# A change to a kernel

A Trainium2 kernel in raw Bass for eight cores. Each change is traced through the code before it is run; then its result is given, and at the end why.

## The inputs

From the reference program:

~~~python
D_MODEL = 1024
BATCH = 1
SEQ = 512
DEPTH = 1
N_META = 16
EPS = 1e-6
NEG_INF = -1e30
FOX_HEADS = 8
FOX_HEAD_DIM = 64
FOX_BLOCK = 128
FOX_W = FOX_HEADS * FOX_HEAD_DIM
GDN_HEADS = 8
GDN_HEAD_DIM = 128
GDN_CHUNK = 64
GDN_CONV = 4
GDN_W = GDN_HEADS * GDN_HEAD_DIM
N_BRANCH = 2
D_FF = 2816
FFN_CONV = 3
IN_SIZES = [FOX_W, FOX_W, FOX_W, FOX_HEADS,
            GDN_W, GDN_W, GDN_W, GDN_HEADS, GDN_HEADS,
            GDN_W,
            N_BRANCH * D_MODEL]
D_IN = int(sum(IN_SIZES))
IN_SPLIT = [int(c) for c in np.cumsum(IN_SIZES)[:-1]]
kernel_name = "hybrid_fox_gdn_convffn_trunk"
_drawn_inputs = setup_inputs
def setup_inputs(seed: int = 0) -> dict:
    key = jax.random.key(seed)
    ks = jax.random.split(key, 20)
    f32 = jnp.float32
    def nrm(k, shape, scale):
        return jax.random.normal(k, shape, f32) * scale
    dt = jnp.exp(jax.random.uniform(ks[7], (DEPTH, GDN_HEADS), f32, np.log(1e-3), np.log(1e-1)))
    return {
        "x": nrm(ks[0], (BATCH, SEQ, D_MODEL), 1.0),
        "meta_tokens": nrm(ks[1], (N_META, D_MODEL), 1.0),
        "norm1_g": 1.0 + nrm(ks[2], (DEPTH, D_MODEL), 0.02),
        "w_in": nrm(ks[3], (DEPTH, D_MODEL, D_IN), D_MODEL ** -0.5),
        "fox_f_bias": 2.0 + nrm(ks[4], (DEPTH, FOX_HEADS), 0.5),
        "fox_q_norm_g": 1.0 + nrm(ks[5], (DEPTH, FOX_HEAD_DIM), 0.02),
        "fox_k_norm_g": 1.0 + nrm(ks[6], (DEPTH, FOX_HEAD_DIM), 0.02),
        "gdn_conv_w": nrm(ks[8], (DEPTH, GDN_CONV, 3 * GDN_W), GDN_CONV ** -0.5),
        "gdn_a_log": jnp.log(jax.random.uniform(ks[9], (DEPTH, GDN_HEADS), f32, 1.0, 16.0)),
        "gdn_dt_bias": jnp.log(jnp.expm1(dt)),
        "gdn_norm_g": 1.0 + nrm(ks[10], (DEPTH, GDN_HEAD_DIM), 0.02),
        "w_branch_a": nrm(ks[11], (DEPTH, FOX_W, D_MODEL), FOX_W ** -0.5),
        "w_branch_b": nrm(ks[12], (DEPTH, GDN_W, D_MODEL), GDN_W ** -0.5),
        "w_out": nrm(ks[13], (DEPTH, D_MODEL, D_MODEL), D_MODEL ** -0.5),
        "norm2_g": 1.0 + nrm(ks[14], (DEPTH, D_MODEL), 0.02),
        "w_up": nrm(ks[15], (DEPTH, D_MODEL, 2 * D_FF), D_MODEL ** -0.5),
        "ffn_conv_w": nrm(ks[16], (DEPTH, FFN_CONV, 2 * D_FF), FFN_CONV ** -0.5),
        "w_down": nrm(ks[17], (DEPTH, D_FF, D_MODEL), D_FF ** -0.5),
    }
def setup_inputs(seed=0):
    import zlib
    import numpy as np
    out = dict(_drawn_inputs(seed))
    spreads = {}
    factors = {'norm1_g': 4.06,
     'fox_q_norm_g': 8.0,
     'fox_k_norm_g': 8.0,
     'gdn_norm_g': 7.487,
     'norm2_g': 12.74}
    for name, (base, spread) in spreads.items():
        noise = np.random.default_rng([zlib.crc32(name.encode()), seed]).standard_normal(out[name].shape)
        drawn = base * np.exp(spread * noise) if base else spread * noise
        out[name] = __import__('jax').numpy.asarray(drawn.astype(out[name].dtype))
    for name, factor in factors.items():
        out[name] = (out[name] * factor).astype(out[name].dtype)
    return out
~~~

## The kernel

This version passes the check below. Parts that the changes do not touch are left out, as marked.

~~~python
from contextlib import ExitStack
import numpy as np
import concourse.bass as bass
import concourse.mybir as mybir
F32 = mybir.dt.float32
F32R = mybir.dt.float32r
ACT = mybir.ActivationFunctionType
ALU = mybir.AluOpType
AX = mybir.AxisListType
P = 128
CORES = 8
D = 1024
SEQ = 512
N_META = 16
L = SEQ + N_META
HL = L // 2
T = 88
NT = L // T
KD = D // P
EPS = 1e-6
FOX_HEADS, FOX_DIM = 8, 64
FOX_BLOCKS = FOX_HEADS * FOX_DIM // P
HEADS, DH = 8, 128
HH = HEADS // 2
# ... lines 25 to 27 left out
OUT_TOKENS = SEQ // CORES
OWN = OUT_TOKENS + FFN_TAPS - 1
# ... lines 30 to 37 left out
UNIT = KD * P
TP = 96
ITEM = HH * T
R_F, R_B, R_G, R_END = 0, 32, 64, 96
R_GRP = 32
R_BE, S_END = 96, 128
SELECTS = HEADS
TB = 32
# ... lines 46 to 51 left out
KV = ([("k", j) for j in range(HEADS)] + [("fk", b) for b in range(FOX_BLOCKS)]
# ... lines 53 to 59 left out
POST = ([("a", n) for n in range(A_UNITS)] + [("b", j) for j in range(KD)] + [("out", j) for j in range(KD)]
        + [("up", n) for n in range(2 * FF_BLOCKS)] + [("down", n) for n in range(FF_BLOCKS)])
RING = 6
# ... lines 63 to 148 left out
def unit_loads():
    loads = [(n % RING, [u]) for n, u in enumerate(UNITS[:-len(POST)])]
    sizes = [1] * RING + [V_UNITS, M_UNITS] + [LATE_UNITS] * len(LATE_PLACES)
    left, place = list(POST), 0
    while left:
        loads.append((place, left[:sizes[place]]))
        left = left[sizes[place]:]
        place = (place + 1) % len(sizes)
    return loads
LOADS = unit_loads()
PLACE = {u: (place, i) for place, units in LOADS for i, u in enumerate(units)}
LAST_THERE = [([[]] + [units for p, units in LOADS[:n] if p == place])[-1] for n, (place, _) in enumerate(LOADS)]
NTH_LOAD = {u: sum(p == place for p, _ in LOADS[:n + 1]) for n, (place, units) in enumerate(LOADS) for u in units}
MLP = [u for u in POST if u[0] in ("up", "down")]
UP_UNITS = sum(u[0] == "up" for u in MLP)
GROUP = 4 * P
GROUP_UNITS = KD * GROUP // UNIT
# ... lines 166 to 173 stand in the diff
    for name, w in widths:
# ... lines 175 to 181 stand in the diff
                              ("fq_gain", 1), ("fk_gain", 1),
                              ("gdn_taps", GDN_TAPS * 2 * HEADS), ("q_taps", GDN_TAPS * HEADS),
                              ("ffn_taps", FFN_TAPS * 2 * FF_BLOCKS)])
def build_trunk(nc, x_t, w_small, w_units, params, consts, selects, mask, tri, tri_solved, out_t):
    ctx = ExitStack()
    with ctx:
        def sb(scope, name, shape, dt=F32):
            return scope.enter_context(nc.sbuf_tensor(name, shape, dt))
        sems = {}
        def sem(name):
            if name not in sems:
                sems[name] = ctx.enter_context(nc.semaphore(name))
            return sems[name]
        cst = sb(ctx, "cst", [P, C_COLS])
        prm = sb(ctx, "prm", [P, P_COLS])
        ones = sb(ctx, "ones", [P, P])
# ... lines 198 to 201 left out
        own_sq_flat = sb(ctx, "own_sq", [P, HEADS * OWN + OWN_PAD])
# ... lines 203 to 207 left out
        with ExitStack() as mixing:
            tok = sb(mixing, "tok", [T, NT, S_END])
            a_coef = sb(mixing, "a_coef", [R_END, 2])
            g_end = sb(mixing, "g_end", [P, HEADS, NT])
            fq = sb(mixing, "fq", [P, FOX_BLOCKS, OWN])
            q_in = sb(mixing, "q_in", [P, HEADS, Q_IN])
            q = sb(mixing, "q", [P, HEADS, OWN])
            q_g = sb(mixing, "q_g", [P, HEADS, OWN])
# ... lines 216 to 224 stand in the diff
                x_in = sb(early, "x_in", [P, KD, L])
                sq = sb(early, "sq", [P, 2, L])
                root1 = sb(early, "root1", [P, L])
                h32 = sb(early, "h32", [P, 2, L])
# ... lines 229 to 235 left out
            with ExitStack() as window:
                h_hi = sb(window, "h_hi", [P, KD, L], F32R)
                h_lo = sb(window, "h_lo", [P, KD, L], F32R)
                w_hi = sb(window, "w_hi", [P, 2, UNIT], F32R)
                w_lo = sb(window, "w_lo", [P, 2, UNIT], F32R)
                conv_in = sb(window, "conv_in", [P, 2, GDN_TAPS - 1 + L])
                work = sb(window, "work", [P, 2, L])
# ... lines 243 to 265 left out
        ob_flat = sb(ctx, "ob", [P, HEADS * OWN + OWN_PAD])
        mixed_flat = sb(ctx, "mixed", [P, KD * OWN + OWN_PAD])
        x_res = sb(ctx, "x_res", [P, KD, OWN])
        h2 = sb(ctx, "h2", [P, KD, OWN])
        r_norm2 = sb(ctx, "r_norm2", [OWN, 1])
        ff_conv = sb(ctx, "ff_conv", [P, 2, 2 * GROUP_BLOCKS, OUT_TOKENS])
        ff_tap = sb(ctx, "ff_tap", [P, 2 * GROUP_BLOCKS, OUT_TOKENS])
# ... lines 273 to 278 stand in the diff
        y_low = sb(ctx, "y_low", [OUT_TOKENS, 2, D // 2])
        ff_u = sb(ctx, "ff_u", [P, FF_BLOCKS, OUT_TOKENS])
        ff_u_parts = sb(ctx, "ff_u_parts", [P, FF_BLOCKS, 2, OUT_TOKENS], F32R)
        mlp_lo = sb(ctx, "mlp_lo", [P, MLP_SLOTS, UNIT], F32R)
        ps = ctx.enter_context(nc.psum_tensor("ps", [P, 8, 512], F32))
        v_tok = v_mem[0:TP, :].rearrange("p (t c) -> p t c", t=NT)
        st = [m_mem[0:R_END, i * L:(i + 1) * L] for i in range(4)]
# ... lines 286 to 288 left out
        UNIT_PLACES = [ring[:, i, :] for i in range(RING)] + [v_mem[:, :], m_mem[:, :]]
# ... lines 290 to 292 left out
        own_sq, fox_o = blocks_of(own_sq_flat, HEADS), blocks_of(fox_o_flat, FOX_BLOCKS)
        fq_root = own_sq[:, FOX_BLOCKS:2 * FOX_BLOCKS, :]
        ob, mixed = (blocks_of(b, KD) for b in (ob_flat, mixed_flat))
        def const(name, rows=P, cols=P):
            return cst[0:rows, CONST[name]:CONST[name] + cols]
        def param(name, i=0, rows=P):
            return prm[0:rows, PARAM[name] + i:PARAM[name] + i + 1]
        def pair(a, rows=P):
            return ps[0:rows, 2 * a:2 * a + 2, 0:HL]
        SIDE = 3
# ... lines 303 to 308 left out
        def own_pair(a, rows=P):
            return ps[0:rows, 2 * a:2 * a + 2, 0:BANK_BLOCKS * OWN]
        def own_halves(ap):
            return ap.rearrange("p (h j) t -> p h (j t)", h=2)
        def flat(ap):
# ... lines 314 to 320 stand in the diff
            return UNIT_PLACES[place][:, at:at + P]
        def wait_loaded(engine, unit):
            engine.wait_ge(sem(f"w_loaded{PLACE[unit][0]}"), 16 * NTH_LOAD[unit])
        SIDE_READY, SIDE_FREE = sem("side_ready"), sem("side_free")
        TAKEN = [sem("taken0"), sem("taken1")]
        UNIT_USED = sem("unit_used")
        def group_blocks(g):
# ... lines 328 to 334 stand in the diff
        def input_low(engine, ops, k):
            engine.wait_ge(sem("n1_hi"), k + 1)
            ops.tensor_tensor(h_lo[:, k, :], h32[:, k % 2, :], h_hi[:, k, :].bitcast(F32), ALU.subtract
                              ).then_inc(sem(f"n1_lo{k % 2}"), 1)
        def taps_over_tokens(i):
            at = PARAM["q_taps"] + i * HEADS
            return prm[:, at:at + HEADS].unsqueeze(2).broadcast_to([P, HEADS, OWN])
# ... lines 342 to 350 left out
        def solve(engine, ops, half, j):
            b, cols = lanes[half], TB - 1 - j
            product, rest = outer(half, j, j, cols), b[:, 0:j, j + 1:]
            if j == 1:
                engine.wait_ge(sem(f"lanes_loaded{half}"), 32)
                ops.memset(b.rearrange("p s t -> p (s t)")[:, ::TB + 1], -1.0).then_inc(sem(f"lane_diag{half}"), 1)
                engine.wait_ge(sem(f"lane_diag{half}"), 1)
            else:
                engine.wait_ge(sem(f"solved{half}"), j - 1)
# ... lines 360 to 362 left out
            engine.wait_ge(sem(f"outer{half}"), j)
            ops.tensor_tensor(rest, rest, product, ALU.subtract).then_inc(sem(f"solved{half}"), 1)
# ... lines 365 to 373 left out
        def inv_t_of(half, c, rows=T):
            return inv_t_wide[0:rows, half, c, 0:HH * T].rearrange("p (j t) -> p j t", j=HH)
        n_scan = (T - 1).bit_length()
        st_sum, to_end = st[1 + n_scan % 2], st[2 - n_scan % 2]
# ... lines 378 to 387 stand in the diff
                at = slice(i * KD // X_PARTS, (i + 1) * KD // X_PARTS)
                sp.dma_start(x_in[:, at, :], x_t[:, at, :]).then_inc(sem(f"x_loaded{i}"), 16)
            sp.dma_start(small_raw[:], w_small).then_inc(sem("small_loaded"), 16)
            def from_lanes(half):
# ... lines 392 to 394 left out
                sp.wait_ge(sem("kv_done"), len(KV))
# ... lines 396 to 400 left out
            for n, (place, units) in enumerate(LOADS):
# ... lines 402 to 405 left out
                for last in LAST_THERE[n]:
                    if last in MLP:
                        wait_low(sp, MLP.index(last))
                    elif last[0] == "kv":
                        sp.wait_ge(sem("w_lo"), last[1] + 1)
                    else:
                        sp.wait_ge(UNIT_USED, USED_NO[last])
# ... lines 413 to 419 left out
                sp.dma_start(there, w_units[at:at + len(units)].rearrange("u p w -> p u w")
                             ).then_inc(sem(f"w_loaded{place}"), 16)
                at += len(units)
            for part in range(2):
                sp.wait_ge(sem(f"y_ready{part}"), 1)
                sp.dma_start(out_t[:, part * D // 2:(part + 1) * D // 2], y_out[:, part, :]).then_inc(sem("stored"), 16)
            sp.wait_ge(sem("stored"), 32)
        @block.gpsimd
        def _(pool):
            pool.dma_start(prm[:], params).then_inc(sem("params_loaded"), 16)
# ... lines 430 to 437 stand in the diff
                pool.wait_ge(sem("w_hi"), u + 1)
                slot = PLACE[("kv", u)][0]
                nc.gpsimd.tensor_tensor(w_lo[:, u % 2, :], ring[:, slot, :], w_hi[:, u % 2, :].bitcast(F32),
                                        ALU.subtract).then_inc(sem("w_lo"), 1)
# ... lines 442 to 444 left out
                if u == len(KV) - 4:
                    pool.wait_ge(SIDE_FREE, SIDE_NO[("mats", HEADS - 1)] + 1)
                    pool.wait_ge(sem("decay_own"), HEADS)
                    nc.gpsimd.memset(work[:], 0.0).then_inc(sem("lanes_zeroed1"), 1)
                if u >= len(KV) - 3:
# ... lines 450 to 453 left out
                    if u < len(KV) - 1:
                        pool.wait_ge(sem("solved1"), POOL_SOLVES * (u - len(KV) + 4))
# ... lines 456 to 471 left out
        def _(pe):
# ... lines 473 to 481 left out
            def window_sums(stationary, buf, out, first=True, last=True):
                for half in range(2):
                    mm = nc.tensor.matmul(out[:, half, :], stationary, buf[:, half * HL:(half + 1) * HL],
                                          start=first, stop=last)
                return mm
# ... lines 487 to 490 left out
            def first(_):
                pe.wait_ge(sem("ones"), 1)
# ... lines 493 to 504 left out
                mm.then_inc(sem("kv_done"), 1)
            def kv(u, part):
# ... lines 507 to 512 left out
                if part == 3:
                    mm.then_inc(sem("kv_done"), 1)
# ... lines 515 to 528 left out
            def k_sum(i):
                pe.wait_ge(sem("k_sq"), i + 1)
                if i == 0:
# ... lines 532 to 538 stand in the diff
                pe.wait_ge(sem("stat_rows"), 4)
                for t in range(NT):
                    mm = nc.tensor.transpose(ps[0:T, 6 + t // 3, (t % 3) * S_END:(t % 3 + 1) * S_END],
                                             stat[:, t * T:(t + 1) * T], const("ident"))
                mm.then_inc(SIDE_READY, 1)
            def q_norm(_):
                side_use(("q_norm", 0))
                pe.wait_ge(sem("q_sq"), 1)
                for half in range(2):
                    mm = nc.tensor.matmul(own_pair(SIDE)[:, half, :], ones[:], own_halves(own_sq)[:, half, :],
                                          start=True, stop=True)
                mm.then_inc(SIDE_READY, 1)
            def fq_norm(_):
                side_use(("fq_norm", 0))
                pe.wait_ge(sem("q_sq"), 2)
# ... lines 554 to 559 stand in the diff
                mm.then_inc(SIDE_READY, 1)
            def k_norm(i):
# ... lines 562 to 589 stand in the diff
                    at = slice(t * T, (t + 1) * T)
                    mm = nc.tensor.matmul(ps[0:T, 6 + t // 3, (t % 3) * T:(t % 3 + 1) * T], k_c[:, m, at],
                                          work[:, m % 2, at], start=True, stop=True)
# ... lines 593 to 793 left out
            pe.wait_ge(sem("mixed"), 2)
            for j in range(KD):
                wait_loaded(pe, ("out", j))
# ... lines 797 to 812 stand in the diff
                pe.wait_ge(sem("n2_sq"), 2)
                for k in range(KD):
# ... lines 815 to 840 stand in the diff
                            nc.tensor.matmul(ps[0:OUT_TOKENS, 4 + j // BANK_BLOCKS, j % BANK_BLOCKS * P:
                                                (j % BANK_BLOCKS + 1) * P], x_res[:, j, FFN_TAPS - 1:], const("ident"),
                                             start=False, stop=False)
# ... lines 844 to 851 stand in the diff
                wait_loaded(act, ("kv", u))
                if u >= 2:
                    act.wait_ge(sem("kv_done"), u - 1)
                slot = PLACE[("kv", u)][0]
                nc.scalar.copy(w_hi[:, u % 2, :], ring[:, slot, :]).then_inc(sem("w_hi"), 1)
            def first(_):
# ... lines 858 to 865 left out
                nc.scalar.copy(small_hi[:], small_raw[:]).then_inc(sem("small_hi"), 1)
                for half in range(2):
                    act.wait_ge(sem("n1_sum"), half + 1)
                    nc.scalar.activation(root1[:, half * HL:(half + 1) * HL], pair(0)[:, half, :], ACT.Sqrt,
                                         bias=param("eps"), scale=1.0 / D).then_inc(sem("n1_rooted"), 1)
                for u in range(2):
                    split(u)
                for k in range(KD):
                    act.wait_ge(sem("n1_h"), k + 1)
                    nc.scalar.copy(h_own[:, k, :], h32[:, k % 2, QI0:])
                    nc.scalar.copy(h_hi[:, k, :], h32[:, k % 2, :]).then_inc(sem("n1_hi"), 1)
                act.wait_ge(sem("selects_loaded"), 16)
                nc.scalar.copy(sel_r[:], sel_raw[:]).then_inc(sem("selects"), 1)
            def gates_a(_):
# ... lines 880 to 882 left out
                nc.scalar.activation(st[2][:], st[1][:], ACT.Exp, scale=-1.0).then_inc(sem("stat_steps"), 1)
                nc.scalar.activation(st[3][R_B:R_G, :], st[0][R_B:R_G, :], ACT.Exp).then_inc(sem("beta"), 1)
                nc.scalar.activation(a_coef[:, 0:1], param("a_log", rows=R_END), ACT.Exp).then_inc(sem("coef"), 1)
                act.wait_ge(sem("stat_steps"), 2)
                nc.scalar.activation(st[1][:], st[2][:], ACT.Ln, bias=1.0).then_inc(sem("stat_steps"), 1)
            def split_rows(src, dst, base, name):
                nc.scalar.copy(dst[base:base + R_GRP, :], src).then_inc(sem(name), 1)
# ... lines 890 to 900 left out
                act.wait_ge(sem("kv_done"), u + 1)
# ... lines 902 to 930 left out
            def key_root(step, scale):
                act.wait_ge(SIDE_READY, SIDE_NO[step] + 1)
                nc.scalar.activation(halves(n_root[:]), pair(SIDE, R_GRP), ACT.Sqrt, bias=param("eps", rows=R_GRP),
                                     scale=scale).then_inc(SIDE_FREE, 1)
# ... lines 935 to 965 left out
            def q_norm(_):
                act.wait_ge(SIDE_READY, SIDE_NO[("q_norm", 0)] + 1)
                nc.scalar.activation(own_halves(own_root[:]), own_pair(SIDE), ACT.Sqrt, bias=param("q_bias"),
                                     scale=float(DH)).then_inc(SIDE_FREE, 1)
# ... lines 970 to 973 left out
            def fq_norm(_):
                act.wait_ge(SIDE_READY, SIDE_NO[("fq_norm", 0)] + 1)
                nc.scalar.activation(flat(fq_root), ps[:, 6, 0:FOX_BLOCKS * OWN], ACT.Sqrt,
                                     bias=param("fq_bias")).then_inc(SIDE_FREE, 1)
# ... lines 978 to 1001 left out
                act.wait_ge(sem("kv_done"), len(KV))
# ... lines 1003 to 1005 left out
                nc.scalar.copy(ident_r[:], const("ident", TP, OWN)).then_inc(sem("mask_r"), 1)
# ... lines 1007 to 1035 left out
            nc.scalar.copy(flat(fox_o), ps[:, 5, 0:FOX_BLOCKS * OWN]).then_inc(sem("fox_taken"), 1)
# ... lines 1037 to 1051 left out
            for n, (c, half) in enumerate(CHAINS):
# ... lines 1053 to 1057 left out
                nc.scalar.copy(flat(u_new[0:T, half, :, :]), ps[0:T, 6 + half, :]).then_inc(sem("u_new"), 1)
# ... lines 1059 to 1064 left out
            for half in range(2):
                blocks = slice(half * HH, (half + 1) * HH)
                act.wait_ge(sem("o_raw"), half + 1)
                nc.scalar.activation(own_sq[:, blocks, :], o_raw[:, blocks, :], ACT.Square).then_inc(sem("o_sq"), 1)
            for half in range(2):
                act.wait_ge(sem("o_sum"), half + 1)
                blocks = slice(half * HH, (half + 1) * HH)
                nc.scalar.activation(flat(own_root[:, blocks, :]), own_pair(0)[:, half, :], ACT.Sqrt, bias=param("eps"),
# ... lines 1073 to 1084 stand in the diff
                act.wait_ge(sem("x_gained"), half + 1)
                nc.scalar.copy(h2_hi[:, blocks, :], h2[:, blocks, :]).then_inc(sem("h2_hi"), 1)
                nc.scalar.activation(own_sq[:, blocks, :], x_res[:, blocks, :], ACT.Square).then_inc(sem("n2_sq"), 1)
            for m in range(len(MLP)):
                g, i = divmod(m, GROUP_UNITS)
                if m == 2:
# ... lines 1091 to 1106 stand in the diff
                                   ).then_inc(sem("ff_u_hi"), 1)
                if i == 1 and 0 <= g - 2 < GROUPS:
                    act.wait_ge(sem("ff_conv"), (g - 1) * CONV_STEPS)
                    if g >= 4:
                        act.wait_ge(sem("ff_u"), g - 3)
                    nc.scalar.activation(ff_silu[:, g % 2, :, :], ff_conv[:, g % 2, 0::2, :], ACT.Silu
                                         ).then_inc(sem("ff_silu"), 1)
            act.wait_ge(sem("kv_done"), len(KV) + len(MLP))
            nc.scalar.copy(y_low[:, 0, :], ps[OUT_TOKENS:P, 4, :]).then_inc(sem("y_low0"), 1)
        @block.vector
        def _(dve):
            nc.vector.memset(own_sq_flat[:, HEADS * OWN:], 0.0)
            nc.vector.memset(fox_o_flat[:, FOX_BLOCKS * OWN:], 0.0)
            nc.vector.memset(ones[:], 1.0).then_inc(sem("ones"), 1)
            def first(_):
# ... lines 1122 to 1132 left out
                nc.vector.tensor_tensor(small_lo[:], small_raw[:], small_hi[:].bitcast(F32),
                                        ALU.subtract).then_inc(sem("small_lo"), 1)
                for half in range(2):
                    there = root1[:, half * HL:(half + 1) * HL]
                    dve.wait_ge(sem("n1_rooted"), half + 1)
                    nc.vector.reciprocal(there, there).then_inc(sem("n1_inverted"), 1)
# ... lines 1139 to 1275 left out
            def q_norm(_):
                dve.wait_ge(SIDE_FREE, SIDE_NO[("q_norm", 0)] + 1)
                nc.vector.reciprocal(own_root[:], own_root[:]).then_inc(sem("q_rec"), 1)
                dve.wait_ge(sem("q_rec"), 1)
                nc.vector.tensor_tensor(q[:], q[:], own_root[:], ALU.mult).then_inc(sem("q_normed"), 1)
            def fq_norm(_):
                root = fq_root
                dve.wait_ge(SIDE_FREE, SIDE_NO[("fq_norm", 0)] + 1)
                nc.vector.reciprocal(root, root).then_inc(sem("q_rec"), 1)
# ... lines 1285 to 1291 left out
            def fk_norm(b):
                dve.wait_ge(SIDE_READY, SIDE_NO[("fk_norm", b)] + 1)
                nc.vector.scalar_tensor_tensor(halves(fk[:, b, :]), halves(fk[:, b, :]), param("fk_gain"), pair(SIDE),
                                               ALU.mult, ALU.mult).then_inc(SIDE_FREE, 1)
            def head_g(m):
# ... lines 1297 to 1299 left out
                nc.vector.tensor_tensor(chunks(decay[:]),
                                        chunks(tok[:, :, m:m + 1].broadcast_to([T, NT, T])),
                                        tiles_of(pair(SIDE, T), T), ALU.subtract).then_inc(SIDE_FREE, 1)
# ... lines 1303 to 1306 left out
            def mats(m):
# ... lines 1308 to 1311 left out
                nc.vector.tensor_tensor(chunks(m_t[:, m // HH, :, m % HH, :]), tiles_of(pair(SIDE, T), T), chunks(decay[:]),
                                        ALU.mult).then_inc(SIDE_FREE, 1)
                nc.vector.tensor_tensor(decay_own[:, m, :], decay[:, NT - 1, OWN_IN_CHUNK:],
# ... lines 1315 to 1321 stand in the diff
                dve.wait_ge(SIDE_READY, SIDE_NO[("aqk", 0)] + 1)
                dve.wait_ge(sem("decay_own"), HEADS)
                nc.vector.tensor_tensor(own_halves(a_t[:]), own_pair(SIDE, T), own_halves(decay_own[:]), ALU.mult
                                        ).then_inc(sem("a_t"), 1)
                nc.vector.tensor_tensor(q_g[:], q[:], e_own, ALU.mult).then_inc(sem("q_g"), 1)
                dve.wait_ge(sem("a_t"), 1)
                nc.vector.sem_inc(SIDE_FREE, 1)
            def fox_in(_):
                dve.wait_ge(sem("kv_done"), len(KV))
                nc.vector.memset(mask_r[64:TP, :].bitcast(F32), 0.0).then_inc(sem("zeroed"), 1)
# ... lines 1332 to 1334 left out
                for side in range(2):
                    rows = slice(side * FOX_DIM, (side + 1) * FOX_DIM)
                    nc.vector.tensor_copy(fq_head[rows, side::2, :], fq[rows, :, :]).then_inc(sem("fq_head"), 1)
# ... lines 1338 to 1345 left out
            def take_solved(half):
# ... lines 1347 to 1349 left out
                nc.vector.scalar_tensor_tensor(blocks, blocks, -1.0, mask, ALU.mult, ALU.mult).then_inc(sem("x_t"), 1)
# ... lines 1351 to 1399 left out
            def take_block(n, which):
# ... lines 1401 to 1409 left out
                scale = tok[:, c, row + half * HH:row + (half + 1) * HH].unsqueeze(2).broadcast_to([T, HH, DH])
# ... lines 1411 to 1454 left out
            for half in range(2):
                blocks = slice(half * HH, (half + 1) * HH)
                dve.wait_ge(sem("o_rooted"), half + 1)
                nc.vector.reciprocal(own_root[:, blocks, :], own_root[:, blocks, :]).then_inc(sem("o_normed"), 1)
                dve.wait_ge(sem("o_normed"), 2 * half + 1)
                nc.vector.scalar_tensor_tensor(o_raw[:, blocks, :], o_raw[:, blocks, :], param("gdn_norm"),
                                               own_root[:, blocks, :], ALU.mult, ALU.mult).then_inc(sem("o_normed"), 1)
# ... lines 1462 to 1469 left out
            for half in range(2):
                blocks = slice(half * HH, (half + 1) * HH)
                dve.wait_ge(UNIT_USED, USED_NO[("b", (half + 1) * HH - 1)])
                nc.vector.tensor_tensor(flat(gate[1][:, blocks, :]), flat(gate[1][:, blocks, :]),
                                        ps[:, 2 + half, 0:HH * OWN], ALU.mult).then_inc(sem("gated"), 1)
                dve.wait_ge(sem("gated"), half + 2)
                nc.vector.tensor_tensor(mixed[:, blocks, :], gate[0][:, blocks, :], gate[1][:, blocks, :], ALU.add
                                        ).then_inc(sem("mixed"), 1)
# ... lines 1478 to 1484 stand in the diff
                blocks = slice(half * HH, (half + 1) * HH)
                dve.wait_ge(UNIT_USED, USED_NO[("out", (half + 1) * HH - 1)])
# ... lines 1487 to 1493 left out
                dve.wait_ge(sem("h2_hi"), half + 1)
                nc.vector.tensor_tensor(h2_lo[:, blocks, :], h2[:, blocks, :], h2_hi[:, blocks, :].bitcast(F32),
                                        ALU.subtract).then_inc(sem("h2_lo"), 1)
            def convolve(g):
# ... lines 1498 to 1504 left out
                for i in range(FFN_TAPS):
                    one = taps[:, :, i:i + 1].broadcast_to([P, blocks, OUT_TOKENS])
                    if i:
                        if i >= 2 or g:
                            dve.wait_ge(sem("ff_conv"), g * CONV_STEPS + 2 * i - 1)
                        nc.vector.tensor_tensor(ff_tap[:], src[:, :, i:i + OUT_TOKENS], one, ALU.mult
                                                ).then_inc(sem("ff_conv"), 1)
                        dve.wait_ge(sem("ff_conv"), g * CONV_STEPS + 2 * i)
                        nc.vector.tensor_tensor(total, total, ff_tap[:], ALU.add).then_inc(sem("ff_conv"), 1)
                    else:
                        nc.vector.tensor_tensor(total, src[:, :, 0:OUT_TOKENS], one, ALU.mult
                                                ).then_inc(sem("ff_conv"), 1)
# ... lines 1517 to 1524 stand in the diff
                if i == 3 and 0 <= g - 2 < GROUPS:
                    dve.wait_ge(sem("ff_silu"), g - 1)
                    nc.vector.tensor_tensor(ff_u[:, group_blocks(g - 2), :], ff_silu[:, g % 2, :, :],
                                            ff_conv[:, g % 2, 1::2, :], ALU.mult).then_inc(sem("ff_u"), 1)
                if i == 2 and 0 <= g - 4 < GROUPS:
                    blocks = group_blocks(g - 4)
                    dve.wait_ge(sem("ff_u_hi"), g - 3)
# ... lines 1532 to 1539 stand in the diff
                dve.wait_ge(sem(f"y_low{part}"), 1)
                nc.vector.tensor_tensor(y_out[:, part, :], ps[0:OUT_TOKENS, 4 + part, :], y_low[:, part, :], ALU.add
                                        ).then_inc(sem(f"y_ready{part}"), 1)
def constants():
    c = np.zeros((P, C_COLS), np.float32)
# ... lines 1545 to 1560 left out
def lay_out(inputs):
# ... lines 1562 to 1570 left out
    def rows(w):
# ... lines 1572 to 1581 left out
        if kind in ("kv", "own"):
# ... lines 1583 to 1606 left out
    for at, sign in ((R_F, -1), (R_B, -1), (R_G, 1)):
# ... lines 1608 to 1635 left out
def kernel(**inputs):
# ... lines 1637 to 1641 left out
    args = [nc.dram_tensor(f"in_{k}", maps[0][f"in_{k}"].shape, mybir.dt.from_np(maps[0][f"in_{k}"].dtype),
                           kind="ExternalInput").ap() for k in names]
# ... lines 1644 to 1650 left out
~~~

## The check

Each version is built for the chip and then run in the instruction-level simulator with its race detector on. The run must end, and the outputs must be finite and agree with the reference within bounds. A version can fail by a data race, a semaphore race, a deadlock, NaN or inf, wrong values, a read of memory that it has not written, or a refusal by the build. The simulator fills memory that was never written with NaN and refuses most reads of bytes that still belong to an earlier tile.

## Change 1, to the kernel above

~~~diff
--- before.py
+++ after.py
@@ -166,8 +166,10 @@
 GROUPS = 2 * D_FF // GROUP
 GROUP_BLOCKS = GROUP // P // 2
 MLP_SLOTS = 6
-ON_POOL = [m for m in range(len(MLP)) if m % GROUP_UNITS == GROUP_UNITS - 1]
-ON_VECTOR = [m for m in range(len(MLP)) if m not in ON_POOL]
+SPLIT_MLP = [m for m, (kind, n) in enumerate(MLP) if kind == "down" or n // GROUP_UNITS % 2 == 0]
+SPLIT_NO = {m: i for i, m in enumerate(SPLIT_MLP)}
+ON_POOL = SPLIT_MLP[GROUP_UNITS - 1::GROUP_UNITS]
+ON_VECTOR = [m for m in SPLIT_MLP if m not in ON_POOL]
 USED_NO = {u: n + 1 for n, u in enumerate([u for u in UNITS if u[0] != "kv" and u not in MLP])}
 def side_by_side(widths):
     at, out = 0, {}
@@ -175,7 +177,7 @@
         out[name] = at
         at += w
     return out, at
-CONST, C_COLS = side_by_side([("ident", P), ("ones64", P), ("row_of", 2 * R_GRP), ("row_of64", 2 * R_GRP),
+CONST, C_COLS = side_by_side([("ident", P), ("ones64", P), ("row_of", R_GRP + P), ("row_of64", R_GRP + P),
                               ("incl", T), ("incl_block", TB)])
 PARAM, P_COLS = side_by_side([("norm1", KD), ("norm2", KD), ("gdn_norm", 1), ("stat_bias", 1), ("stat_sign", 1),
                               ("a_log", 1), ("eps", 1), ("q_bias", 1), ("fq_bias", 1),
@@ -216,9 +218,9 @@
             e_own = q_in[:, :, 0:OWN]
             decay_own = sb(mixing, "decay_own", [T, HEADS, OWN])
             nf_hl = sb(mixing, "nf_hl", [P, L], F32R)
-            g_hl = sb(mixing, "g_hl", [2 * R_GRP, L], F32R)
-            b_hl = sb(mixing, "b_hl", [2 * R_GRP, L], F32R)
-            n_hl = sb(mixing, "n_hl", [2 * R_GRP, L], F32R)
+            g_hl = sb(mixing, "g_hl", [P, L], F32R)
+            b_hl = sb(mixing, "b_hl", [P, L], F32R)
+            n_hl = sb(mixing, "n_hl", [P, L], F32R)
             sel_r = sb(mixing, "sel_r", [P, SELECTS, P], F32R)
             n_root = sb(mixing, "n_root", [R_GRP, L])
             with ExitStack() as early:
@@ -273,6 +275,8 @@
         ff_silu = sb(ctx, "ff_silu", [P, 2, GROUP_BLOCKS, OUT_TOKENS])
         h2_hi = sb(ctx, "h2_hi", [P, KD, OWN], F32R)
         h2_lo = sb(ctx, "h2_lo", [P, KD, OWN], F32R)
+        h2_n = sb(ctx, "h2_n", [P, KD, OWN])
+        r_rows = sb(ctx, "r_rows", [P, OWN])
         mlp_hi = sb(ctx, "mlp_hi", [P, MLP_SLOTS, UNIT], F32R)
         up_tok = sb(ctx, "up_tok", [OWN, 2, GROUP])
         y_out = sb(ctx, "y_out", [OUT_TOKENS, 2, D // 2])
@@ -314,7 +318,7 @@
             return ap.rearrange("p j t -> p (j t)")
         def row_of(n, name="row_of"):
             at = CONST[name] + R_GRP - 1 - n
-            return cst[:, at:at + R_GRP]
+            return cst[:, at:at + P]
         def unit_tile(unit, k):
             place, i = PLACE[unit]
             at = i * UNIT + k * P
@@ -328,7 +332,9 @@
             return slice(g * GROUP_BLOCKS, (g + 1) * GROUP_BLOCKS)
         CONV_STEPS = 2 * FFN_TAPS - 1
         def wait_low(engine, m):
-            if m in ON_POOL:
+            if m not in SPLIT_NO:
+                engine.wait_ge(sem("kv_done"), len(KV) + m + 1)
+            elif m in ON_POOL:
                 engine.wait_ge(sem("w_lo"), len(KV) + ON_POOL.index(m) + 1)
             else:
                 engine.wait_ge(sem("w_lo_mlp"), ON_VECTOR.index(m) + 1)
@@ -378,10 +384,11 @@
         CHAINS = [(c, half) for c in range(NT) for half in range(2)]
         block = ctx.enter_context(nc.Block())
         def split_low(engine, ops, m):
-            engine.wait_ge(sem("w_hi"), len(KV) + m + 1)
+            slot = SPLIT_NO[m] % MLP_SLOTS
+            engine.wait_ge(sem("w_hi"), len(KV) + SPLIT_NO[m] + 1)
             place, i = PLACE[MLP[m]]
-            return ops.tensor_tensor(mlp_lo[:, m % MLP_SLOTS, :], UNIT_PLACES[place][:, i * UNIT:(i + 1) * UNIT],
-                                     mlp_hi[:, m % MLP_SLOTS, :].bitcast(F32), ALU.subtract)
+            return ops.tensor_tensor(mlp_lo[:, slot, :], UNIT_PLACES[place][:, i * UNIT:(i + 1) * UNIT],
+                                     mlp_hi[:, slot, :].bitcast(F32), ALU.subtract)
         @block.sync
         def _(sp):
             for i in range(X_PARTS):
@@ -430,8 +437,11 @@
             pool.wait_ge(sem(f"x_loaded{X_PARTS - 1}"), 16)
             pool.dma_start(cst[:], consts).then_inc(sem("const_loaded"), 16)
             pool.dma_start(sel_raw[:], selects).then_inc(sem("selects_loaded"), 16)
-            nc.gpsimd.memset(v_tok[64:TP, :, :], 0.0).then_inc(sem("v_tok_zeroed"), 1)
-            pool.wait_ge(sem("v_tok_zeroed"), 1)
+            nc.gpsimd.memset(v_tok[64:TP, :, :], 0.0).then_inc(sem("pool_start"), 1)
+            pool.wait_ge(sem("pool_start"), 1)
+            for rows in (n_hl, g_hl, b_hl):
+                nc.gpsimd.memset(rows[2 * R_GRP:P, :].bitcast(F32), 0.0).then_inc(sem("pool_start"), 1)
+            pool.wait_ge(sem("pool_start"), 4)
             def solve_after(j):
                 return min(len(KV) - 3 + (j - 1) // POOL_SOLVES, len(KV) - 1)
             for u in range(len(KV)):
@@ -532,7 +542,7 @@
                     side_use(("k_root", 0))
                     pe.wait_ge(sem("const_loaded"), 16)
                 last = i == HEADS - 1
-                mm = window_sums(row_of(i), work[:, i % 2, :], pair(SIDE, R_GRP), i == 0, last)
+                mm = window_sums(row_of(i), work[:, i % 2, :], pair(SIDE), i == 0, last)
                 mm.then_inc(SIDE_READY if last else sem("k_sum"), 1)
             def tok_turn(_):
                 side_use(("tok", 0))
@@ -554,6 +564,7 @@
                 nc.tensor.matmul(ps[:, 6, 0:FOX_BLOCKS * OWN], const("ones64"), flat(own_sq[:, 0:FOX_BLOCKS, :]),
                                  start=True, stop=True).then_inc(SIDE_READY, 1)
             def spread(select, rows):
+                pe.wait_ge(sem("pool_start"), 4)
                 for half in range(2):
                     mm = nc.tensor.matmul(ps[:, 6 + half, 0:HL], select, rows[:, half * HL:(half + 1) * HL],
                                           start=True, stop=True)
@@ -562,28 +573,28 @@
                 side_use(("k_norm", i))
                 pe.wait_ge(sem("n_split"), 2)
                 pe.wait_ge(sem("selects"), 1)
-                spread(sel_r[0:2 * R_GRP, i, :], n_hl)
+                spread(sel_r[:, i, :], n_hl)
             def fk_sum(first):
                 if first == 0:
                     side_use(("fk_root", 0))
                 for b in range(first, first + 2):
                     pe.wait_ge(sem("fk_sq"), b + 1)
-                    mm = window_sums(row_of(2 * b, "row_of64"), work[:, b % 2, :], pair(SIDE, R_GRP), b == 0,
+                    mm = window_sums(row_of(2 * b, "row_of64"), work[:, b % 2, :], pair(SIDE), b == 0,
                                      b == FOX_BLOCKS - 1)
                     mm.then_inc(SIDE_READY if b == FOX_BLOCKS - 1 else sem("fk_sum"), 1)
             def fk_norm(b):
                 side_use(("fk_norm", b))
                 pe.wait_ge(sem("n_split"), 4)
                 at = 2 * b * P + P - FOX_DIM
-                spread(sel_r[0:2 * R_GRP, :, :].rearrange("p n c -> p (n c)")[:, at:at + P], n_hl)
+                spread(sel_r[:].rearrange("p n c -> p (n c)")[:, at:at + P], n_hl)
             def head_g(m):
                 side_use(("head_g", m))
                 pe.wait_ge(sem("g_split"), 2)
-                spread(sel_r[0:2 * R_GRP, m, :], g_hl)
+                spread(sel_r[:, m, :], g_hl)
             def head_b(m):
                 side_use(("head_b", m))
                 pe.wait_ge(sem("b_split"), 2)
-                spread(sel_r[0:2 * R_GRP, m, :], b_hl)
+                spread(sel_r[:, m, :], b_hl)
             def mats(m):
                 side_use(("mats", m))
                 for t in range(NT):
@@ -797,16 +808,16 @@
                 post_block(("out", j), j // BANK_BLOCKS, j % BANK_BLOCKS, mixed_flat).then_inc(UNIT_USED, 1)
             def mlp_products(out, m, x, at, first, last):
                 hi, lo = x
-                w_hi_at, w_lo_at = (w[:, m % MLP_SLOTS, at:at + GROUP] for w in (mlp_hi, mlp_lo))
+                w_hi_at, w_lo_at = (w[:, SPLIT_NO[m] % MLP_SLOTS, at:at + GROUP] for w in (mlp_hi, mlp_lo))
                 nc.tensor.matmul(out, hi, w_hi_at, start=first, stop=False)
                 nc.tensor.matmul(out, hi, w_lo_at, start=False, stop=False)
                 return nc.tensor.matmul(out, lo, w_hi_at, start=False, stop=last)
             def turn_up(g):
-                pe.wait_ge(sem("up_taken"), g + 1)
+                pe.wait_ge(sem("up_taken"), g // 2 + 1)
                 if g >= 2:
                     pe.wait_ge(sem("ff_conv"), (g - 1) * CONV_STEPS)
                 for j in range(GROUP // P):
-                    mm = nc.tensor.transpose(ps[:, 2 + g % 2, j * OWN:(j + 1) * OWN], up_tok[:, g % 2, j * P:(j + 1) * P],
+                    mm = nc.tensor.transpose(ps[:, 2 + g % 2, j * OWN:(j + 1) * OWN], up_tok[:, g // 2 % 2, j * P:(j + 1) * P],
                                              const("ident", OWN, OWN))
                 mm.then_inc(sem("up_turned"), 1)
             def second_norm():
@@ -815,26 +826,45 @@
                     mm = nc.tensor.matmul(ps[0:OWN, 6, 0:1], own_sq[:, k, :], ones[:, 0:1], start=(k == 0),
                                           stop=(k == KD - 1))
                 mm.then_inc(sem("n2_sum"), 1)
+                for k in range(KD):
+                    mm = nc.tensor.matmul(ps[:, 7, 0:OWN], ones[:], own_sq[:, k, :], start=(k == 0), stop=(k == KD - 1))
+                mm.then_inc(sem("n2_sum"), 1)
+            def up_native(m, g, i):
+                wait_loaded(pe, MLP[m])
+                pe.wait_ge(sem("n2_rooted"), 5)
+                if g >= 2:
+                    pe.wait_ge(sem("ff_conv"), (g - 1) * CONV_STEPS)
+                for kk in range(KD // GROUP_UNITS):
+                    k = i * KD // GROUP_UNITS + kk
+                    for j in range(GROUP // P):
+                        mm = nc.tensor.matmul(ps[:, 2 + g % 2, j * OWN:(j + 1) * OWN],
+                                              unit_tile(MLP[m], kk * GROUP // P + j), h2_n[:, k, :],
+                                              start=(k == 0 and j == 0),
+                                              stop=(k == KD - 1 and j == GROUP // P - 1))
+                return mm
             for m, (kind, n) in enumerate(MLP):
-                wait_low(pe, m)
+                if m in SPLIT_NO:
+                    wait_low(pe, m)
                 if m in (0, GROUP_UNITS // 2):
                     pe.wait_ge(sem("h2_lo"), 1 + m // (GROUP_UNITS // 2))
-                if kind == "up":
+                if m not in SPLIT_NO:
+                    mm = up_native(m, n // GROUP_UNITS, n % GROUP_UNITS)
+                elif kind == "up":
                     g, i = divmod(n, GROUP_UNITS)
-                    if i == 0 and g >= 2:
-                        pe.wait_ge(sem("up_taken"), g - 1)
+                    if i == 0 and g >= 4:
+                        pe.wait_ge(sem("up_taken"), g // 2 - 1)
                     for kk in range(KD // GROUP_UNITS):
                         k = i * KD // GROUP_UNITS + kk
-                        mm = mlp_products(ps[0:OWN, g % 2, :], m, (h2_hi[:, k, :], h2_lo[:, k, :]), kk * GROUP,
+                        mm = mlp_products(ps[0:OWN, g // 2 % 2, :], m, (h2_hi[:, k, :], h2_lo[:, k, :]), kk * GROUP,
                                           k == 0, k == KD - 1)
                 else:
                     pe.wait_ge(sem("ff_u_lo"), n // GROUP_BLOCKS + 1)
                     both = ff_u_parts[:, n, :, :].rearrange("p s t -> p (s t)")
                     for part in range(2):
                         cols = slice(part * GROUP, (part + 1) * GROUP)
-                        nc.tensor.matmul(ps[:, 4 + part, :], both, mlp_hi[:, m % MLP_SLOTS, cols],
+                        nc.tensor.matmul(ps[:, 4 + part, :], both, mlp_hi[:, SPLIT_NO[m] % MLP_SLOTS, cols],
                                          start=(n == 0), stop=False)
-                        mm = nc.tensor.matmul(ps[:, 4 + part, :], both, mlp_lo[:, m % MLP_SLOTS, cols],
+                        mm = nc.tensor.matmul(ps[:, 4 + part, :], both, mlp_lo[:, SPLIT_NO[m] % MLP_SLOTS, cols],
                                               start=False, stop=(n == FF_BLOCKS - 1))
                     if n == 0:
                         for j in range(KD):
@@ -844,8 +874,11 @@
                 mm.then_inc(sem("kv_done"), 1)
                 if m == 1:
                     second_norm()
-                if m % GROUP_UNITS == 0 and 1 <= m // GROUP_UNITS <= GROUPS:
-                    turn_up(m // GROUP_UNITS - 1)
+                g, i = divmod(m, GROUP_UNITS)
+                if i == 0 and g % 2 and g <= GROUPS:
+                    turn_up(g - 1)
+                elif i == GROUP_UNITS - 1 and g % 2 and g < GROUPS:
+                    nc.tensor.sem_inc(sem("up_turned"), 1)
         @block.scalar
         def _(act):
             def split(u):
@@ -1073,12 +1106,13 @@
                                      scale=1.0 / DH).then_inc(sem("o_rooted"), 1)
             def split_high(m):
                 wait_loaded(act, MLP[m])
-                if m >= MLP_SLOTS:
-                    act.wait_ge(sem("kv_done"), len(KV) + m - MLP_SLOTS + 1)
+                s = SPLIT_NO[m]
+                if s >= MLP_SLOTS:
+                    act.wait_ge(sem("kv_done"), len(KV) + SPLIT_MLP[s - MLP_SLOTS] + 1)
                 place, i = PLACE[MLP[m]]
-                nc.scalar.copy(mlp_hi[:, m % MLP_SLOTS, :], UNIT_PLACES[place][:, i * UNIT:(i + 1) * UNIT]
+                nc.scalar.copy(mlp_hi[:, s % MLP_SLOTS, :], UNIT_PLACES[place][:, i * UNIT:(i + 1) * UNIT]
                                ).then_inc(sem("w_hi"), 1)
-            for m in range(MLP_SLOTS):
+            for m in SPLIT_MLP[0:MLP_SLOTS]:
                 split_high(m)
             for half in range(2):
                 blocks = slice(half * HH, (half + 1) * HH)
@@ -1091,16 +1125,19 @@
                     act.wait_ge(sem("n2_sum"), 1)
                     nc.scalar.activation(r_norm2[:], ps[0:OWN, 6, 0:1], ACT.Sqrt, bias=param("eps", rows=OWN),
                                          scale=1.0 / D).then_inc(sem("n2_rooted"), 1)
-                if i == GROUP_UNITS - 1 and g < GROUPS:
+                    act.wait_ge(sem("n2_sum"), 2)
+                    nc.scalar.activation(r_rows[:], ps[:, 7, 0:OWN], ACT.Sqrt, bias=param("eps"), scale=1.0 / D
+                                         ).then_inc(sem("n2_rooted"), 1)
+                if i == GROUP_UNITS - 1 and g < GROUPS and g % 2 == 0:
                     act.wait_ge(sem("kv_done"), len(KV) + m + 1)
                     if g == 0:
-                        act.wait_ge(sem("n2_rooted"), 2)
-                    if g >= 2:
-                        act.wait_ge(sem("up_turned"), g - 1)
-                    nc.scalar.activation(up_tok[:, g % 2, :], ps[0:OWN, g % 2, :], ACT.Copy, scale=r_norm2[:]
+                        act.wait_ge(sem("n2_rooted"), 4)
+                    if g >= 4:
+                        act.wait_ge(sem("up_turned"), g - 3)
+                    nc.scalar.activation(up_tok[:, g // 2 % 2, :], ps[0:OWN, g // 2 % 2, :], ACT.Copy, scale=r_norm2[:]
                                          ).then_inc(sem("up_taken"), 1)
-                if m + MLP_SLOTS < len(MLP):
-                    split_high(m + MLP_SLOTS)
+                if SPLIT_NO.get(m, len(MLP)) + MLP_SLOTS < len(SPLIT_MLP):
+                    split_high(SPLIT_MLP[SPLIT_NO[m] + MLP_SLOTS])
                 if i == 2 and 0 <= g - 3 < GROUPS:
                     act.wait_ge(sem("ff_u"), g - 2)
                     nc.scalar.copy(ff_u_parts[:, group_blocks(g - 3), 0, :], ff_u[:, group_blocks(g - 3), :]
@@ -1315,7 +1352,7 @@
                                         const("incl", T, T)[:, OWN_IN_CHUNK:], ALU.mult).then_inc(sem("decay_own"), 1)
             def turn_v(b):
                 dve.wait_ge(SIDE_READY, SIDE_NO[("turn_v", b)] + 1)
-                dve.wait_ge(sem("v_tok_zeroed"), 1)
+                dve.wait_ge(sem("pool_start"), 1)
                 nc.vector.tensor_copy(chunks(v_tok[0:T, :, b * P:(b + 1) * P]),
                                       tiles_of(ps[0:T, 6:8, 0:3 * P], P)).then_inc(SIDE_FREE, 1)
             def aqk(_):
@@ -1478,7 +1515,7 @@
             def split_mlp(m):
                 if m in ON_VECTOR:
                     split_low(dve, nc.vector, m).then_inc(sem("w_lo_mlp"), 1)
-            for m in range(MLP_SLOTS):
+            for m in SPLIT_MLP[0:MLP_SLOTS]:
                 split_mlp(m)
             dve.wait_ge(sem("x_own"), 16)
             for half in range(2):
@@ -1517,8 +1554,12 @@
             for m in range(len(MLP)):
                 g, i = divmod(m, GROUP_UNITS)
                 if m == 2:
-                    dve.wait_ge(sem("n2_rooted"), 1)
+                    dve.wait_ge(sem("n2_rooted"), 2)
                     nc.vector.reciprocal(r_norm2[:], r_norm2[:]).then_inc(sem("n2_rooted"), 1)
+                    nc.vector.reciprocal(r_rows[:], r_rows[:]).then_inc(sem("n2_rooted"), 1)
+                    dve.wait_ge(sem("n2_rooted"), 4)
+                    nc.vector.tensor_tensor(h2_n[:], h2[:], r_rows[:].unsqueeze(1).broadcast_to([P, KD, OWN]), ALU.mult
+                                            ).then_inc(sem("n2_rooted"), 1)
                 if i == 1 and 1 <= g <= GROUPS:
                     dve.wait_ge(sem("up_turned"), g)
                     convolve(g - 1)
@@ -1532,8 +1573,8 @@
                     nc.vector.tensor_tensor(ff_u_parts[:, blocks, 1, :], ff_u[:, blocks, :],
                                             ff_u_parts[:, blocks, 0, :].bitcast(F32), ALU.subtract
                                             ).then_inc(sem("ff_u_lo"), 1)
-                if m + MLP_SLOTS < len(MLP):
-                    split_mlp(m + MLP_SLOTS)
+                if SPLIT_NO.get(m, len(MLP)) + MLP_SLOTS < len(SPLIT_MLP):
+                    split_mlp(SPLIT_MLP[SPLIT_NO[m] + MLP_SLOTS])
             dve.wait_ge(sem("kv_done"), len(KV) + len(MLP))
             nc.vector.tensor_copy(y_low[:, 1, :], ps[OUT_TOKENS:P, 5, :]).then_inc(sem("y_low1"), 1)
             for part in range(2):
~~~

### Trace

1. The diff, in order.
- Constants: `SPLIT_MLP`, `SPLIT_NO`, `ON_POOL`, `ON_VECTOR`; `row_of` and `row_of64` widen to 160 columns.
- `g_hl`, `b_hl`, `n_hl` grow to 128 partitions. New `h2_n`, `r_rows`.
- `wait_low` and `split_low` go by `SPLIT_NO`; sp waits on `kv_done` for unsplit units.
- Pool: `v_tok_zeroed` becomes `pool_start`, plus three memsets.
- PE: k sums and fk sums write 128 rows in banks 6-7; `spread` has K=128; up groups use banks `g // 2 % 2`; new `up_native` writes bank `2 + g % 2`; bank 7 gets a second norm sum; `up_turned` gains a bare `sem_inc`.
- Act and DVE: `n2_sum` reaches 2, `n2_rooted` reaches 5, and only even groups go through `up_tok`.

2. Numbers. `GROUP` = 512, `GROUP_UNITS` = 4, `GROUPS` = 11, `UP_UNITS` = 44, and there are 22 down units, so `MLP` has 66. Even groups give 24 split units; with down that is 46. `SPLIT_MLP` starts 0,1,2,3,8,9,10,11,16,17,18. `ON_POOL` takes positions 3, 7, ..., 43. `OWN` = 66, `CONV_STEPS` = 5.

3. Can `row_of(n)` leave its block? For n=0, local columns 31 to 158; for n=7, 24 to 151. The width is 160, so it fits. The lines filling these constants are left out; with the one at local column 31, output rows from 32 up become zero sums, and `key_root` reads only `R_GRP` rows.

4. Are rows 64-127 of the three `_hl` buffers written before the K=128 matmuls? The memsets cover `rows[2 * R_GRP:P, :]`, each adding 1 to `pool_start`, which already had 1 from `v_tok`. `spread` waits for 4, so all of them have landed. DVE's wait for 1 can only be met by the `v_tok` memset, because Pool waits for 1 before issuing the others. `sel_r[:]` is copied whole from `sel_raw`. This is closed by `pe.wait_ge(sem("pool_start"), 4)`.

5. Slot reuse. `split_high` for s=6 (m=10) waits `kv_done` for `SPLIT_MLP[0]`; for s=10 (m=18) it waits `len(KV) + 9`, the end of m=8. Both low splitters wait for `w_hi` of the same s, so `mlp_lo` inherits that. The last, s=45, is issued at s=39. PE indexes by `SPLIT_NO[m] % 6`. All agree.

6. Can the longer lookahead deadlock? Act's first six splits now need m=9 loaded before `h2_hi` is made. One cycle of places holds at least the six ring units plus `V_UNITS` and `M_UNITS`, whose values are left out. `v_tok` and four `L`-wide rows suggest large places, but the deciding lines are unseen. Later, act at m=3 wants m=17, yet takes `up_tok` first, and PE can do m=4-9 without anything further from act. No cycle is found in the printed lines.

7. `up_native`. Unit i holds k=2i and 2i+1. Tile index `kk * 4 + j` runs 0-7. The stationary is [128,128] and the moving operand is `h2_n[:, k, :]`, [128,66], both fp32. Output columns reach 264 of 512. Does a single start flag suffice for four column groups? By the Trainium skill's PSUM page, a first matmul clears the bits of the whole bank in the quadrants it writes; j=1-3 then find clear bits and overwrite, and later k values add. No other write to bank 3 interleaves: turns are now for even groups only, in bank 2. This is sound.

8. Who last read bank 3? For g=1 it was DVE's `gated`, before `mixed`, which PE waits for. For g=3 the wait is `ff_conv` >= 10, the end of convolve(1). For g=9 it is 40, the end of convolve(7). Closed.

9. Norms. PE makes `n2_sum` 1 then 2. Act roots both: `n2_rooted` 1, 2. DVE waits 2, inverts both (3, 4), waits 4, and makes `h2_n` (5). PE waits 5 before reading it. `ones[:]` puts the same sum on every partition, and the scale matches. Act waits for 4 before using `r_norm2`. Closed.

10. Even groups. g=2 uses bank 1, whose residual reader is covered by `h2_lo` >= 2 at m=2. g=4 reuses bank 0 after `up_taken` >= 1. Act rewrites `up_tok` slot 0 at g=4 after `up_turned` >= 1, that is `turn_up(0)`. The indices match.

11. Counts on `up_turned`: `turn_up(0)` at m=4 gives 1, the bare increment after m=7 gives 2, `turn_up(2)` at m=12 gives 3, and so on to 10 at m=39 and 11 at m=44. DVE's convolve(g-1) waits for g. The totals are right.

12. What does `nc.tensor.sem_inc(sem("up_turned"), 1)` order? It follows matmuls whose completion goes to `kv_done`, with no PE wait between. The Trainium skill's PSUM page says semaphore ops run on the sequencer, which waits only for dispatch of earlier instructions, and that such an increment is no completion signal. The DVE use in `aqk` waits on `a_t` before its `sem_inc`; here no such wait exists.

13. Does convolve(1) then read bank 3 too early? DVE at m=8 first runs `split_mlp(18)`, waiting `w_hi` >= `len(KV)` + 11; act gave that after `kv_done` >= `len(KV)` + 9, and matmuls complete in order, so m=7 had ended. At m=40 the same holds with s=26, again on Vector. The native bank is covered by this detour.

14. Does the early increment harm the other wait? DVE at m=5 waits `up_turned` >= 1 for convolve(0), meant for `turn_up(0)`'s last transpose. After that transpose PE issues m=5, 6, 7: 24 matmuls, with waits only on loads and on `n2_rooted` and no wait on PE work. The queue is 64 deep, so the sequencer can reach the `sem_inc` with the transposes still unfinished. The value 1 can then come from either increment.

15. Does a detour cover that wait? At m=4 DVE splits nothing, since `SPLIT_NO.get(4, 66) + 6` exceeds 46. At m=3 it splits m=17, which rests on `kv_done` for m=3 only. Nothing orders the transposes into bank 2 ahead of convolve(0) except the ambiguous semaphore. The same holds for `turn_up(2)` at m=12 and the increment after m=15, against the wait for 3.

16. Space grows by 2112 + 264 + 768 bytes per partition; the total cannot be formed from the printed lines.

17. Weighing. Arithmetic, banks and counts hold. The one open fault is that a completion increment and an unguarded sequencer increment on `up_turned` are not ordered, so a wait can be met by the wrong one; a read of bank 2 under the transposes would be its consequence. The forecast is a semaphore race, with some chance that the checker treats the bare increment as following completed PE work, in which case it passes.

Verdict before the run: it fails with a semaphore race (chance of passing: 39 in 100).

### Result

The version failed with a semaphore race.

~~~text
SemaphoreRace: PE (I-3556) increments semaphore 205:up_turned from 1 to 2 and is not ordered after DVE (I-5728)'s wait for it >= 1, which can be met by PE (I-3525) (incremented it to 1) and also by this update: on hardware the wait may pass after either.
~~~

## Trying a fix

Step 14 found this fault. I-3525 is likely the last transpose of `turn_up(0)`, PE (I-3556) the bare `sem_inc` after m=7, and DVE (I-5728) the wait of `convolve(0)`. PE must wait for `up_turned` >= g and for its products before each bare increment.

~~~diff
--- before.py
+++ after.py
@@ -879,4 +879,6 @@
                     turn_up(g - 1)
                 elif i == GROUP_UNITS - 1 and g % 2 and g < GROUPS:
+                    pe.wait_ge(sem("up_turned"), g)
+                    pe.wait_ge(sem("kv_done"), len(KV) + m + 1)
                     nc.tensor.sem_inc(sem("up_turned"), 1)
         @block.scalar
~~~

Before the bare increment for g = 1, 3, 5, 7, 9 the count is exactly g, so the first wait orders it after every increment that DVE's wait for g counts. The second wait makes it follow the native products in bank 3. Both waits rest on work already issued by PE, so no deadlock is added and the totals stay 1 to 11. What remains is the unprinted space total, the wider lookahead over the places, or another hidden race. Chance of passing: 85 in 100.

The patched version passed the check.

The run confirms that this race is gone and no hidden fault shows; the patched version was not run on a chip. It cures the fault at all five odd groups. Which of the two waits is needed was not tested, so "PE must wait" for both is too strong: carrying DVE's odd-group signal on `kv_done` would serve too. PE gives up issuing the next products before the native group ends.

## Why change 1 failed

For a wait for at least a count, an increment that it did not count is safe when it is ordered after the wait or after the increments that the wait counted. The message reports that the bare increment is not ordered after DVE's wait and can meet it. Its place after the transposes in PE's program does not order it after their completion: by the Trainium skill's PSUM page, a sequencer increment fires once earlier instructions are dispatched, not completed. On a chip the wait could pass while the transposes still write bank 2, giving wrong data or a bank collision. That harm follows from the page and is not run. Before the change every `up_turned` increment rode on a transpose completion.

The trace in hindsight. The forecast of the trace was right. Step 14 decided it, resting on step 12's reading of the bare increment and on step 15, which found no detour for convolve(0). The message settles the doubt whether the checker treats the bare increment as ordered. Step 6 rested on the left-out `V_UNITS` and `M_UNITS`, step 3 on left-out constants, and step 16 left the space total open; the patched version's pass shows no failure from any of them in the check. The second race of step 15, at the wait for 3, is closed by the same two waits, since they stand before the bare increment of all odd groups.

To carry over. When a change replaces a completion increment by a bare `sem_inc` to keep a semaphore's count in step, check whether earlier waits on that semaphore could be met by it before the real producer completes.
